# A change to a kernel

A Trainium2 kernel in Tile for eight cores. Each change is traced through the code before it is run; then its result is given, and at the end why.

## The reference

~~~python
import jax, jax.numpy as jnp
from jax import lax
import numpy as np
D_MODEL = 2048
BATCH = 1
SEQ = 256
DEPTH = 1
D_MIX = D_MODEL
CONV_W = D_MIX // 2
CONV_GROUPS = 16
GLA_HEADS = 4
GLA_DV = D_MIX - CONV_W
HEAD_V = GLA_DV // GLA_HEADS
GLA_DK = GLA_DV // 2
HEAD_K = GLA_DK // GLA_HEADS
GATE_RANK = 16
GATE_TAU = 16
CHUNK = 64
CONV_K = 3
D_FF = 5632
EPS = 1e-6
D_IN = 3 * CONV_W + 2 * GLA_DK + 2 * GLA_DV + GATE_RANK
kernel_name = "hybrid_conv_gla_convffn_adaln"
def rmsnorm(x, w):
    x32 = x.astype(jnp.float32)
    y = x32 * lax.rsqrt(jnp.mean(x32 * x32, axis=-1, keepdims=True) + EPS)
    return (y * w.astype(jnp.float32)).astype(x.dtype)
def causal_dwconv3(u, w):
    s = u.shape[1]
    up = jnp.pad(u, ((0, 0), (CONV_K - 1, 0), (0, 0)))
    return up[:, :s] * w[0] + up[:, 1:s + 1] * w[1] + up[:, 2:] * w[2]
def gla_chunked(q, k, v, log_a):
    bsz, s, h, dk = q.shape
    dv = v.shape[-1]
    nc = s // CHUNK
    def to_chunks(t):
        return t.reshape(bsz, nc, CHUNK, h, t.shape[-1]).transpose(1, 0, 3, 2, 4).astype(jnp.float32)
    mask = jnp.tril(jnp.ones((CHUNK, CHUNK), dtype=bool))[None, None, :, :, None]
    def step(state, inp):
        qc, kc, vc, gc = inp
        b = jnp.cumsum(gc, axis=2)
        diff = b[:, :, :, None, :] - b[:, :, None, :, :]
        decay = jnp.exp(jnp.where(mask, diff, -jnp.inf))
        scores = jnp.einsum('bhid,bhjd,bhijd->bhij', qc, kc, decay)
        o = jnp.einsum('bhij,bhje->bhie', scores, vc) + jnp.einsum('bhid,bhde->bhie', qc * jnp.exp(b), state)
        b_last = b[:, :, -1:, :]
        state = jnp.exp(b_last[:, :, 0, :])[..., None] * state + jnp.einsum(
            'bhjd,bhje->bhde', kc * jnp.exp(b_last - b), vc)
        return state, o
    state0 = jnp.zeros((bsz, h, dk, dv), jnp.float32)
    _, o = lax.scan(step, state0, (to_chunks(q), to_chunks(k), to_chunks(v), to_chunks(log_a)))
    return o.transpose(1, 0, 3, 2, 4).reshape(bsz, s, h, dv)
def hybrid_mixer(h, w_in, conv_w, gate_w2, gate_b, gla_norm_w, w_out):
    bsz, s, _ = h.shape
    proj = h @ w_in
    splits = np.cumsum([CONV_W, CONV_W, CONV_W, GLA_DK, GLA_DK, GLA_DV, GLA_DV])
    cb, cc, cx, q, k, v, r, a_lr = jnp.split(proj, splits, axis=-1)
    y_conv = cb * causal_dwconv3(cc * cx, conv_w)
    log_a = jax.nn.log_sigmoid((a_lr @ gate_w2 + gate_b).astype(jnp.float32)) / GATE_TAU
    q = q.reshape(bsz, s, GLA_HEADS, HEAD_K) * (HEAD_K ** -0.5)
    k = k.reshape(bsz, s, GLA_HEADS, HEAD_K)
    v = v.reshape(bsz, s, GLA_HEADS, HEAD_V)
    log_a = log_a.reshape(bsz, s, GLA_HEADS, HEAD_K)
    o = gla_chunked(q, k, v, log_a).astype(h.dtype)
    o = rmsnorm(o, gla_norm_w) * jax.nn.silu(r.reshape(bsz, s, GLA_HEADS, HEAD_V))
    y_gla = o.reshape(bsz, s, GLA_DV)
    return jnp.concatenate([y_conv, y_gla], axis=-1) @ w_out
def conv_ffn(h, w_up, ffn_conv_w, w_down):
    u = causal_dwconv3(h @ w_up, ffn_conv_w)
    g, val = jnp.split(u, 2, axis=-1)
    return (jax.nn.silu(g) * val) @ w_down
def setup_float32(seed: int = 0) -> dict:
    key = jax.random.key(0)
    ks = jax.random.split(key, 20)
    n = jax.random.normal
    f = jnp.float32
    L = DEPTH
    return {
        "x": n(ks[0], (BATCH, SEQ, D_MODEL), f),
        "c": n(ks[1], (BATCH, D_MODEL), f),
        "w_mod": n(ks[2], (L, D_MODEL, 6 * D_MODEL), f) * (0.5 * D_MODEL ** -0.5),
        "b_mod": 0.01 * n(ks[3], (L, 6 * D_MODEL), f),
        "mix_pre_w": 1.0 + 0.05 * n(ks[4], (L, D_MODEL), f),
        "mix_post_w": 1.0 + 0.05 * n(ks[5], (L, D_MODEL), f),
        "w_in": n(ks[6], (L, D_MODEL, D_IN), f) * D_MODEL ** -0.5,
        "conv_w": n(ks[7], (L, CONV_K, CONV_W), f) * CONV_K ** -0.5,
        "gate_w2": n(ks[8], (L, GATE_RANK, GLA_DK), f) * GATE_RANK ** -0.5,
        "gate_b": 0.01 * n(ks[9], (L, GLA_DK), f),
        "gla_norm_w": 1.0 + 0.05 * n(ks[10], (L, HEAD_V), f),
        "w_out": n(ks[11], (L, D_MIX, D_MODEL), f) * D_MIX ** -0.5,
        "ffn_pre_w": 1.0 + 0.05 * n(ks[12], (L, D_MODEL), f),
        "ffn_post_w": 1.0 + 0.05 * n(ks[13], (L, D_MODEL), f),
        "w_up": n(ks[14], (L, D_MODEL, 2 * D_FF), f) * D_MODEL ** -0.5,
        "ffn_conv_w": n(ks[15], (L, CONV_K, 2 * D_FF), f) * CONV_K ** -0.5,
        "w_down": n(ks[16], (L, D_FF, D_MODEL), f) * D_FF ** -0.5,
    }
def reference_float32(x, c, w_mod, b_mod, mix_pre_w, mix_post_w, w_in, conv_w, gate_w2, gate_b, gla_norm_w,
              w_out, ffn_pre_w, ffn_post_w, w_up, ffn_conv_w, w_down):
    c_act = jax.nn.silu(c)
    for l in range(DEPTH):
        mod = (c_act @ w_mod[l] + b_mod[l])[:, None, :]
        sh_m, sc_m, g_m, sh_f, sc_f, g_f = jnp.split(mod, 6, axis=-1)
        h = rmsnorm(x, mix_pre_w[l]) * (1 + sc_m) + sh_m
        y = hybrid_mixer(h, w_in[l], conv_w[l], gate_w2[l], gate_b[l], gla_norm_w[l], w_out[l])
        x = x + g_m * rmsnorm(y, mix_post_w[l])
        h = rmsnorm(x, ffn_pre_w[l]) * (1 + sc_f) + sh_f
        y = conv_ffn(h, w_up[l], ffn_conv_w[l], w_down[l])
        x = x + g_f * rmsnorm(y, ffn_post_w[l])
    return x
_drawn_inputs = setup_float32
def setup_float32(seed=0):
    import zlib
    import numpy as np
    out = dict(_drawn_inputs(seed))
    spreads = {}
    factors = {'b_mod': 3.431,
     'mix_post_w': 3.486,
     'gate_b': 8.0,
     'gla_norm_w': 7.809,
     'ffn_pre_w': 2.985,
     'ffn_post_w': 3.92}
    for name, (base, spread) in spreads.items():
        noise = np.random.default_rng([zlib.crc32(name.encode()), seed]).standard_normal(out[name].shape)
        drawn = base * np.exp(spread * noise) if base else spread * noise
        out[name] = __import__('jax').numpy.asarray(drawn.astype(out[name].dtype))
    for name, factor in factors.items():
        out[name] = (out[name] * factor).astype(out[name].dtype)
    return out
def setup_inputs():
    return {k: jnp.asarray(v).astype(jnp.bfloat16) for k, v in setup_float32(0).items()}
def reference(**inputs):
    out = reference_float32(**{k: v.astype(jnp.float32) for k, v in inputs.items()})
    return jax.tree.map(lambda v: v.astype(jnp.bfloat16), out)
~~~

## The kernel

This version passes the check below. Parts that the changes do not touch are left out, as marked.

~~~python
import numpy as np
import ml_dtypes
import concourse.bass as bass
import concourse.tile as tile
from concourse import mybir
BF = mybir.dt.bfloat16
F32 = mybir.dt.float32
ALU = mybir.AluOpType
ACTF = mybir.ActivationFunctionType
EPS = 1e-6
D = 2048
DFF = 5632
GROUPS = [list(range(8))]
QK_SCALE = 128.0 ** -0.5
def input_shard_spec():
    return {
        "w_out": (None, ("core_a", "core_b", "hbm"), None),
        "w_down": (None, ("core_a", "core_b", "hbm"), None),
    }
def _level_masks():
    j = np.arange(128)[:, None]
    i = np.arange(128)[None, :]
    m = np.zeros((128, 8, 128), np.float32)
    for l in range(7):
        b = 1 << l
        m[:, l + 1, :] = (i // (2 * b) == j // (2 * b)) & ((i // b) % 2 == 1) & ((j // b) % 2 == 0)
    m[:, 0, :] = i == j
    return (m * QK_SCALE).astype(ml_dtypes.bfloat16)
def kernel(tc, ins, outs):
    nc = tc.nc
    out = outs[0]
    V, S, P, G = nc.vector, nc.scalar, nc.tensor, nc.gpsimd
    ET = mybir.EngineType
    ident_d = nc.inline_tensor(np.eye(128, dtype=ml_dtypes.bfloat16), "ident")
# ... lines 35 to 44 left out
    with ExitStack() as es:
        wp = es.enter_context(tc.tile_pool(name="wp", bufs=1))
        t8 = es.enter_context(tc.tile_pool(name="t8", bufs=3))
        cp = es.enter_context(tc.tile_pool(name="cp", bufs=1))
        mp = es.enter_context(tc.tile_pool(name="mp", bufs=2))
        rp = es.enter_context(tc.tile_pool(name="rp", bufs=1))
        ps = es.enter_context(tc.tile_pool(name="ps", bufs=4, space=bass.MemoryType.PSUM))
        mA_rx = rp.tile([128, 8, 4], F32, name="mA_rx")
        mB_rx = rp.tile([128, 8, 2], F32, name="mB_rx")
        mS_rx = rp.tile([128, 8, 2], F32, name="mS_rx")
        mH_rx = rp.tile([128, 8, 2], F32, name="mH_rx")
        mC_rx = rp.tile([128, 8, 2], F32, name="mC_rx")
        y_rx = [rp.tile([128, 8, 256], BF, name=f"y_rx{i}") for i in range(2)]
        h_rx = rp.tile([128, 16, 256], BF, name="h_rx")
        f_rx = [t[:].rearrange("p a b -> p (a b)") for t in y_rx]
# ... lines 60 to 64 left out
        def send(dst, src, **kw):
            sm = next(sems)
            inc = cc.remote_dma_broadcast_einops(dst, src, remote_sem=sm, **kw)
            cc.wait_inc(sm, inc, acquire=[dst])
        def allgather(dst, src):
            send(dst, src, repeat="R p f -> S p R f")
        chain = []
        DEPTH = 3
        SYNC = mybir.DependencyInfo(mybir.DependencyClass.Sync, mybir.DependencyReason.DATA)
        todo = []
        held = []
        def load(dst, src):
            todo.append((dst, src))
        def hold(inst):
            held.append(inst)
        def issue(n=1000):
            for dst, src in todo[:n]:
                i = nc.sync.dma_start(out=dst, in_=src)
                if len(chain) >= DEPTH:
                    tc.add_manual_dep(i.ins, chain[-DEPTH].ins.name, SYNC, reason="pace")
                while held:
                    tc.add_manual_dep(i.ins, held.pop().ins.name, SYNC, reason="send first")
                chain.append(i)
            del todo[:n]
        def small(dst, src):
            return nc.sync.dma_start(out=dst, in_=src)
        epsc = cp.tile([128, 1], F32, name="epsc")
        G.memset(epsc[:], EPS)
        def rsqrt(dst, src, scale=1.0):
            S.activation(dst, src, ACTF.Ln, bias=epsc[0:dst.shape[0], :], scale=scale)
            S.activation(dst, dst, ACTF.Exp, scale=-0.5)
        def bank(tag="b", bufs=None):
            return ps.tile([128, 512], F32, tag=tag, name=tag, **({"bufs": bufs} if bufs else {}))
        def joint():
            S.preload_act_table_set("natural_log_exp_and_others")
        def silu_set():
            S.preload_act_table(ACTF.Silu)
        ident = cp.tile([128, 128], BF, name="ident")
        identf = cp.tile([128, 128], F32, name="identf")
        masks = cp.tile([128, 8, 128], BF, name="masks")
        selt = cp.tile([128, 240], BF, name="selt")
        blkt = cp.tile([128, 128], F32, name="blkt")
        isgla = cp.tile([128, 1], mybir.dt.int32, name="isgla")
        crow = cp.tile([128, 16], BF, name="crow")
        cact = cp.tile([128, 16], BF, name="cact")
        browA = cp.tile([1, 512], BF, name="browA")
        browB = cp.tile([1, 4, 256], BF, name="browB")
        one1 = cp.tile([1, 1], BF, name="one1")
        onesD = cp.tile([128, 128], BF, name="onesD")
        onesH = cp.tile([128, 128], BF, name="onesH")
        vr1 = cp.tile([16, 128], BF, name="vr1")
        vrows = cp.tile([96, 128], BF, name="vrows")
        vecs = cp.tile([128, 96], F32, name="vecs")
        prew = cp.tile([128, 16], F32, name="prew")
        gw = cp.tile([32, 128], BF, name="gw")
        xown = cp.tile([32, 2048], BF, name="xown")
        alr = cp.tile([32, 256], BF, name="alr")
        act = cp.tile([128, 6, 256], BF, name="act")
        wA = wp.tile([128, 16, 512], BF, tag="mAC", name="wA")
        wB = wp.tile([128, 16, 768], BF, tag="mBwd", name="wB")
        win = wp.tile([128, 12544], BF, tag="winwg", name="win")
        wa = win[:, 0:256].rearrange("p (k f) -> p k f", f=16)
        wq = win[:, 256:2304].rearrange("p (k f) -> p k f", f=128)
        wk = win[:, 2304:4352].rearrange("p (k f) -> p k f", f=128)
        w1 = win[:, 4352:8448].rearrange("p (k f) -> p k f", f=256)
        w2 = win[:, 8448:12544].rearrange("p (k f) -> p k f", f=256)
        wout = wp.tile([128, 2, 2048], BF, name="wout")
        x_sb = t8.tile([128, 2, 2048], BF, tag="t8", name="x_sb")
        S_sb = cp.tile([128, 8, 2, 128], BF, name="S_sb")
        V.memset(S_sb[:, 0:2, :, :], 0.0)
        wsrc = S_sb[:, 0:2, :, :].rearrange("p a b c -> p (a b c)")
        def warm(n):
            bd = ps.tile([128, 512], F32, tag="tr", name="warm", bufs=2)
            for _ in range(n):
                P.matmul(bd[:], wsrc[:, 0:128], wsrc, start=True, stop=True)
# ... lines 140 to 144 left out
        S.dma_start(out=crow[:], in_=ins["c"][0].rearrange("(p k) -> p k", k=16))
        S.dma_start(out=ident[:], in_=ident_d[:, :])
# ... lines 147 to 177 left out
        S.dma_start(out=vr1[:], in_=rows("mix_pre_w"))
# ... lines 179 to 186 left out
            def gsmall(dst, src):
                G.dma_start(out=dst, in_=src)
# ... lines 189 to 203 left out
        xn = t8.tile([128, 2, 2048], BF, tag="t8", name="xn")
        sq = t8.tile([128, 2, 2048], BF, tag="t8", name="sq")
        ssx = cp.tile([128, 2], F32, name="ssx")
        rsx = cp.tile([128, 2], F32, name="rsx")
        ssp = cp.tile([128, 2, 2], F32, name="ssp")
        XC = 1152
# ... lines 210 to 217 left out
        xnT = t8.tile([128, 16, 256], BF, tag="t8", name="xnT")
        def mod_cols(w, c0, brow, ncol, krange, acc):
            for k in krange:
                if k == 0:
                    for j in range(ncol):
                        P.matmul(acc[:, j:j + 1], brow(j), one1[:], start=(j == 0), stop=False, skip_group_check=True)
                for j in range(ncol):
                    P.matmul(acc[:, j:j + 1], w[:, k, c0 + j * 128:c0 + (j + 1) * 128], cact[:, k:k + 1],
                             start=False, stop=(k == 15), skip_group_check=True)
        def mod_res(acc, ncol, nm):
            res = cp.tile([128, ncol], F32, name=nm)
            i = (S.copy if nm in ("mB", "mS", "mH") else V.tensor_copy)(res[:], acc[:, 0:ncol])
            return res, i
        warm(20)
        bv1 = ps.tile([128, 16], BF, tag="s", name="trv1", bufs=2)
        P.transpose(bv1[:, 0:16], vr1[:], ident[0:16, 0:16])
        S.copy(prew[:], bv1[:, 0:16])
        accA = bank()
        bA = lambda j: browA[0:1, j * 128:(j + 1) * 128]
        for h in range(2):
            for q in range(4):
                b = ps.tile([128, 4, 128], BF, tag=("tr", "s")[q // 2], name="tr", bufs=2)
                for t in range(4):
                    dt_ = 4 * q + t
                    P.transpose(b[:, t, :], xn[:, h, dt_ * 128:(dt_ + 1) * 128], ident[:])
                dst = xnT[:, 4 * q:4 * q + 4, h * 128:(h + 1) * 128]
                if h == 0 and q % 2 == 1:
                    S.copy(dst, b[:])
                else:
                    V.tensor_copy(dst, b[:])
            if h == 0:
                silu_set()
                S.activation(cact[:], crow[:], ACTF.Silu)
                joint()
        mod_cols(wA, 0, bA, 4, range(0, 16), accA)
        mA, mA_copy = mod_res(accA, 4, "mA")
        allgather(mA_rx[:], mA[:])
        hold(mA_copy)
        smalls()
        def late_vectors():
            bv = ps.tile([128, 96], BF, tag="tr", name="trv", bufs=2)
            P.transpose(bv[:, 0:96], vrows[:], ident[0:96, 0:96])
            V.tensor_copy(vecs[:], bv[:, 0:96])
        xT = cp.tile([128, 2, 2, 8, 16], F32, name="xT")
        def own_x():
            V.tensor_copy(identf[:], ident[:])
            bx = bank()
            for j in range(2):
                for c in range(8):
                    t, pos = 2 * c + j, 8 * j + c
                    P.matmul(bx[:, pos * 32:(pos + 1) * 32], xown[:, t * 128:(t + 1) * 128], ident[0:32, 0:32],
                             start=True, stop=True)
            S.copy(xT[:].rearrange("p h a b c -> p (a b) h c"), bx[:].rearrange("p (q h c) -> p q h c", h=2, c=16))
        warm(8)
        preA = cp.tile([128, 16], F32, name="preA")
        V.scalar_tensor_tensor(preA[:], mA_rx[:, 4:8, :].rearrange("p a b -> p (a b)"), 1.0, prew[:],
                               ALU.add, ALU.mult)
        shm = mA_rx[:, 0:4, :].rearrange("p a b -> p (a b)")
        hT = t8.tile([128, 16, 256], BF, tag="t8", name="hT")
        for t in range(16):
            if t % 3 == 2:
                S.activation(hT[:, t, :], xnT[:, t, :], ACTF.Identity, bias=shm[:, t:t + 1], scale=preA[:, t:t + 1])
            else:
                V.tensor_scalar(hT[:, t, :], xnT[:, t, :], preA[:, t:t + 1], shm[:, t:t + 1], ALU.mult, ALU.add)
        def proj(dst, w, c0, m):
            for k in range(16):
                P.matmul(dst, w[:, k, c0:c0 + m], hT[:, k, :], start=(k == 0), stop=(k == 15))
                yield
        def run(g, n=1000):
            for _ in range(n):
                if next(g, 0) == 0:
                    return
        def seq(*gs):
            for g in gs:
                for _ in g:
                    yield 1
        ba = bank()
        bq = bank()
        qg = proj(bq[:, 0:256], wq, 0, 128)
        for k in range(16):
            for h in range(2):
                P.matmul(ba[:, h * 16:(h + 1) * 16], hT[:, k, h * 128:(h + 1) * 128], wa[:, k, :],
                         start=(k == 0 and h == 0), stop=(k == 15), skip_group_check=True)
            run(qg, 1)
        alt = cp.tile([128, 32], BF, name="alt")
        V.tensor_copy(alt[:], ba[:, 0:32])
        kg = proj(bq[:, 256:512], wk, 0, 128)
        run(kg, 3)
        bat = ps.tile([16, 256], BF, tag="tr", name="bat", bufs=2)
        for h in range(2):
            P.transpose(bat[:, h * 128:(h + 1) * 128], alt[:, h * 16:(h + 1) * 16], ident[:])
        V.tensor_copy(alr[0:16, :], bat[:])
        run(kg, 4)
        bg = bank()
        P.matmul(bg[:, 0:256], gw[0:17, :], alr[0:17, :], start=True, stop=True)
        run(kg)
        z = t8.tile([128, 256], F32, tag="m2", name="z", bufs=6)
        zn = t8.tile([128, 256], F32, tag="m2", name="zn", bufs=6)
        ga = cp.tile([128, 256], F32, name="ga")
        qk = cp.tile([128, 2, 256], BF, name="qk")
        S.copy(qk[:, 0, :], bq[:, 0:256])
        S.activation(z[:], bg[:, 0:256], ACTF.Abs)
        S.activation(zn[:], z[:], ACTF.Exp, scale=-1.0)
        S.activation(zn[:], zn[:], ACTF.Ln, bias=1.0)
        V.scalar_tensor_tensor(ga[:], bg[:, 0:256], 0.0, zn[:], ALU.min, ALU.subtract)
        S.copy(qk[:, 1, :], bq[:, 256:512])
        S.activation(ga[:], ga[:], ACTF.Exp, scale=1.0 / 16)
        b1 = [bank(), None]
        b2 = [bank(), None]
        def projh(b, w, h):
            for t in range(2):
                for k in range(16):
                    P.matmul(b[:, t * 128:(t + 1) * 128], w[:, k, t * 128:(t + 1) * 128],
                             hT[:, k, h * 128:(h + 1) * 128], start=(k == 0), stop=(k == 15))
                    yield 1
        dA = seq(projh(b1[0], w1, 0), projh(b2[0], w2, 0))
        qp = cp.tile([128, 256], BF, name="qp")
        kq = cp.tile([128, 256], BF, name="kq")
        vc = cp.tile([128, 2, 256], BF, name="vc")
        vt = cp.tile([128, 2, 256], BF, name="vt")
        Ts = [ga]
        V.tensor_tensor(qp[:], qk[:, 0, :], ga[:], ALU.mult)
        G.tensor_copy(kq[:], qk[:, 1, :])
        lev = [ps.tile([128, 2, 2, 128], F32, tag="s", name=f"lev{i}", bufs=2) for i in range(4)]
        def smm(l, lhs, rhs):
            for h in range(2):
                P.matmul(lev[l // 2][:, l % 2, h, :], lhs[:, h * 128:(h + 1) * 128],
                         rhs[:, h * 128:(h + 1) * 128], start=True, stop=True)
        def half(h):
            return slice(h * 128, h * 128 + 128)
        def pair_view(b):
            return b[:, 0:256].rearrange("p (t s) -> p t s", t=2)
        def v_tok(h):
            bt = ps.tile([128, 2, 128], BF, tag="tr", name="trvt", bufs=2)
            for t in range(2):
                P.transpose(bt[:, t, :], vc[:, t, half(h)], ident[:])
            S.copy(vt[:, h, :], bt[:].rearrange("p a b -> p (a b)"))
        run(dA, 8)
        smm(0, qk[:, 1, :], qk[:, 0, :])
        for l in range(7):
            if l == 4:
                S.copy(vc[:, :, half(0)], pair_view(b1[0]))
                late_vectors()
            run(dA, 8)
            if l == 6:
                v_tok(0)
            smm(l + 1, kq, qp)
            B = 1 << l
            nb = 256 // (2 * B)
            qv = qp[:].rearrange("p (n t b) -> p n t b", t=2, b=B)
            kv = kq[:].rearrange("p (n t b) -> p n t b", t=2, b=B)
            tv = Ts[l][:].rearrange("p (n t) -> p n t", t=2)
            V.tensor_tensor(qv[:, :, 1, :], qv[:, :, 1, :], tv[:, :, 0].unsqueeze(2).to_broadcast([128, nb, B]), ALU.mult)
            G.tensor_tensor(kv[:, :, 0, :], kv[:, :, 0, :], tv[:, :, 1].unsqueeze(2).to_broadcast([128, nb, B]), ALU.mult)
            if l < 6:
                T2 = cp.tile([128, nb], F32, name=f"T{l}")
                V.tensor_tensor(T2[:], tv[:, :, 0], tv[:, :, 1], ALU.mult)
                Ts.append(T2)
            if l % 2 == 0:
                i = l // 2
                V.tensor_tensor(S_sb[:, 2 * i:2 * i + 2, :, :], lev[i][:],
                                masks[:, 2 * i:2 * i + 2, :].unsqueeze(2).to_broadcast([128, 2, 2, 128]), ALU.mult)
        b1[1], b2[1] = bank(), bank()
        dB = seq(projh(b1[1], w1, 1), projh(b2[1], w2, 1))
        sr = cp.tile([128, 2, 256], BF, name="sr")
        u = t8.tile([128, 2, 256], F32, tag="m2", name="u", bufs=6)
        cv = t8.tile([128, 2, 256], F32, tag="m2", name="cv", bufs=6)
        bos = [bank("s", 2), bank("s", 2)]
        osq = cp.tile([128, 512], BF, name="osq")
        bss = [None, None]
        rso = cp.tile([128, 256], F32, name="rso")
        og = cp.tile([128, 2, 256], BF, name="og")
        yg = cp.tile([128, 2, 256], BF, name="yg")
        y = cp.tile([128, 2, 256], BF, name="y")
        ysend = [t8.tile([128, 8, 16, 16], BF, tag="ys", name=f"ys{i}", bufs=2) for i in range(2)]
        S128 = cp.tile([128, 128], BF, name="S128")
        sg_t = [None, None]
        def conv_in(h):
            hs = half(h)
            V.tensor_tensor(u[:, :, hs], vc[:, :, hs], pair_view(b2[h]), ALU.mult)
            for t in range(2):
                G.tensor_scalar(cv[:, t, hs], u[:, t, hs], vecs[:, 54 + t:55 + t], None, ALU.mult)
        def sigmoid_in(h):
            rc = t8.tile([128, 256], F32, tag="m2", name="rc", bufs=6)
            sg_t[h] = rc
            V.tensor_scalar(rc[:], b2[h][:, 0:256], -1.0, 80.0, ALU.mult, ALU.min)
        def sigmoid(h):
            rc = sg_t[h]
            S.activation(rc[:], rc[:], ACTF.Exp)
            S.activation(rc[:], rc[:], ACTF.Ln, bias=1.0)
            S.activation(rc[:], rc[:], ACTF.Exp, scale=-1.0)
        def conv_mix(h):
            lo, hs = h * 128, half(h)
            for t in range(2):
                for sft, kk in ((1, 1), (2, 0)):
                    a = max(lo, sft)
                    V.scalar_tensor_tensor(cv[:, t, a:lo + 128], u[:, t, a - sft:lo + 128 - sft],
                                           vecs[:, 50 + 2 * kk + t:51 + 2 * kk + t], cv[:, t, a:lo + 128],
                                           ALU.mult, ALU.add)
            V.tensor_tensor(y[:, :, hs], qk[:, :, hs], cv[:, :, hs], ALU.mult)
        def gate_mix(h):
            V.tensor_tensor(sr[:, :, half(h)], pair_view(b2[h]), sg_t[h][:].rearrange("p (t s) -> p t s", t=2), ALU.mult)
            for d in range(2):
                V.scalar_tensor_tensor(og[:, d, half(h)], bos[h][:, d * 128:(d + 1) * 128],
                                       vecs[:, 48 + d:49 + d], sr[:, d, half(h)], ALU.mult, ALU.mult)
        def gla_mix(h):
            hs = half(h)
            V.tensor_tensor(yg[:, :, hs], og[:, :, hs], rso[:, hs].unsqueeze(1).to_broadcast([128, 2, 128]), ALU.mult)
            V.copy_predicated(y[:, :, hs], isgla[:].unsqueeze(2).to_broadcast([128, 2, 128]), yg[:, :, hs])
        def attend(h):
            for d in range(2):
                o_ = bos[h][:, d * 128:(d + 1) * 128]
                for l in range(8):
                    P.matmul(o_, vt[:, h, d * 128:(d + 1) * 128], S_sb[:, l, h, :], start=(l == 0),
                             stop=(l == 7 and h == 0))
                if h == 1:
                    P.matmul(o_, vt[:, 0, d * 128:(d + 1) * 128], S128[:], start=False, stop=True)
            S.activation(osq[:, h * 256:(h + 1) * 256], bos[h][:, 0:256], ACTF.Square)
        def norm(h):
            bss[h] = ps.tile([128, 512], F32, tag="tr", name="bss", bufs=2)
            for d in range(2):
                P.matmul(bss[h][:, 0:128], onesH[:], osq[:, h * 256 + d * 128:h * 256 + (d + 1) * 128],
                         start=(d == 0), stop=(d == 1))
            rsqrt(rso[:, half(h)], bss[h][:, 0:128])
        def w_out(h, qs, on_act):
            for q in qs:
                b = ps.tile([128, 512], F32, tag="tr", name="wob", bufs=2) if q % 2 else bank()
                for a in range(4):
                    pos = 4 * q + a
                    dt_ = 2 * (pos % 8) + pos // 8
                    for f in range(2):
                        P.matmul(b[:, a * 128:(a + 1) * 128], wout[:, f, dt_ * 128:(dt_ + 1) * 128], y[:, f, half(h)],
                                 start=(f == 0), stop=(f == 1))
                dst = ysend[h][:, :, 4 * q:4 * q + 4, :].rearrange("p r a t -> p a r t")
                src = b[:].rearrange("p (a r t) -> p a r t", a=4, t=16)
                i = (S.copy if q in on_act else V.tensor_copy)(dst, src)
            return i
        def y_send(h):
            send(y_rx[h][:], ysend[h][:].rearrange("p r a b -> p r (a b)"), rearrange="R p S f -> S p R f")
        def mod_ag(c0, q, nm, rx, tag):
            acc = ps.tile([128, 512], F32, tag=tag, name="acc" + nm, bufs=2)
            mod_cols(wB, c0, lambda j: browB[0:1, q, j * 128:(j + 1) * 128], 2, range(16), acc)
            res, _ = mod_res(acc, 2, nm)
            allgather(rx[:], res[:])
        sigmoid_in(0)
        conv_in(0)
        sigmoid(0)
        b128 = bank()
        P.matmul(b128[:, 0:128], kq[:, 0:128], qp[:, 128:256], start=True, stop=True)
        V.tensor_scalar(S128[:], b128[:, 0:128], QK_SCALE, None, ALU.mult)
        run(dB, 8)
        attend(0)
        run(dB, 8)
        norm(0)
        conv_mix(0)
        gate_mix(0)
        run(dB, 16)
        S.copy(vc[:, :, half(1)], pair_view(b1[1]))
        run(dB, 16)
        mod_ag(0, 0, "mB", mB_rx, "tr")
        run(dB)
        v_tok(1)
        gla_mix(0)
        conv_in(1)
        sigmoid_in(1)
        w_out(0, (0, 1), (0, 1))
        sigmoid(1)
        hold(w_out(0, (2, 3), ()))
        y_send(0)
        attend(1)
        mod_ag(256, 2, "mS", mS_rx, "tr")
        norm(1)
        conv_mix(1)
        gate_mix(1)
        gla_mix(1)
        own_x()
        wdn = wp.tile([128, 6, 2048], BF, tag="mBwd", name="wdn")
        wug = wp.tile([128, 16, 704], BF, tag="winwg", name="wug")
        wuv = wp.tile([128, 16, 704], BF, name="wuv")
        wC = wp.tile([128, 16, 256], BF, tag="mAC", name="wC")
# ... lines 498 to 505 left out
        for f in range(5):
            load(wdn[:, f, :], wd[f * 128:(f + 1) * 128, :])
        load(wdn[64:128, 5, :], wd[640:704, :])
        issue(1)
        small(selt[:], sel_d[:, :])
        small(blkt[:], blk_d[:, :])
        small(browB[:, 3, :], bmod[:, bass.ds(pid * 256 + 10240, 256)])
        v3 = lambda ap: ap.rearrange("p (a b) -> p a b", b=16)
        bc_d = lambda t_: t_[:].rearrange("p a b -> p (a b)").unsqueeze(2).to_broadcast([128, 16, 16])
        bc_t = lambda ap: ap.unsqueeze(1).to_broadcast([128, 16, 16])
        jc = lambda ap: ap.rearrange("p c j -> p j c")
        vjc = lambda c0: vecs[:, c0:c0 + 16].rearrange("p (c j) -> p j c", j=2)
        gm = cp.tile([128, 2, 8], F32, name="gm")
        f2A = cp.tile([128, 2, 8], F32, name="f2A")
        shf = cp.tile([128, 2, 8], F32, name="shf")
        x1 = [cp.tile([128, 16, 16], F32, name=f"x1{h}") for h in range(2)]
        x1t = [cp.tile([128, 256], F32, name=f"x1t{h}") for h in range(2)]
        def square(src, tag):
            s2 = cp.tile([128, 16, 16], BF, name=f"s2{tag}")
            S.activation(s2[:], src, ACTF.Square)
            return s2
        def rms(s2, tag):
            bs = bank()
            for t in range(16):
                P.matmul(bs[:, 0:16], onesD[:], s2[:, t, :], start=(t == 0), stop=(t == 15))
            rs = cp.tile([128, 16], F32, name=f"rs{tag}")
            rsqrt(rs[:], bs[:, 0:16])
            return rs
        def y_sum(h):
            b = bank()
            for s in range(8):
                P.matmul(b[:, 0:256], ident[:], y_rx[h][:, s, :], start=(s == 0), stop=(s == 7))
            s2 = square(v3(b[:, 0:256]), f"y{h}")
            V.tensor_tensor(x1[h][:], v3(b[:, 0:256]), bc_d(gm), ALU.mult)
            return s2
        def x_mid(h, ry):
            X = x1[h][:]
            V.tensor_tensor(X, X, bc_t(ry[:]), ALU.mult)
            i = V.tensor_tensor(X, X, xT[:, h, :, :, :].rearrange("p a b c -> p (a b) c"), ALU.add)
            return square(X, f"x{h}"), i
        def h_out(h, r2):
            h2 = t8.tile([128, 16, 16], F32, tag="m2", name="h2", bufs=6)
            h2b = cp.tile([128, 16, 16], BF, name=f"h2b{h}")
            V.tensor_tensor(h2[:], x1[h][:], bc_d(f2A), ALU.mult)
            V.tensor_tensor(h2[:], h2[:], bc_t(r2[:]), ALU.mult)
            V.tensor_tensor(h2b[:], h2[:], bc_d(shf), ALU.add)
            allgather(hh_rx[h], h2b[:].rearrange("p a b -> p (a b)"))
        V.tensor_tensor(gm[:], jc(mB_rx[:]), vjc(0), ALU.mult)
        V.scalar_tensor_tensor(f2A[:], jc(mS_rx[:]), 1.0, vjc(16), ALU.add, ALU.mult)
        sy = y_sum(0)
        w_out(1, (0, 1), (0,))
        ry = rms(sy, "y0")
        sx, xi = x_mid(0, ry)
        w_out(1, (2, 3), (2,))
        y_send(1)
        issue(4)
        hold(xi)
        mod_ag(512, 1, "mH", mH_rx, "s")
        rx = rms(sx, "x0")
        V.tensor_copy(shf[:], jc(mH_rx[:]))
        h_out(0, rx)
        sy = y_sum(1)
        ry = rms(sy, "y1")
        sx, _ = x_mid(1, ry)
        rx = rms(sx, "x1")
        h_out(1, rx)
        issue()
        silu_set()
        kpos = lambda k: (k % 2) * 8 + k // 2
        def hk(k, h=None):
            p_ = kpos(k)
            r_ = slice(0, 16) if h is None else slice(8 * h, 8 * h + 8)
            return h_rx[:, r_, p_ * 16:(p_ + 1) * 16]
        def conv_tile(b, vcol, step_, nm):
            wv = [vecs[:, vcol + step_ * i:vcol + step_ * i + 1] for i in range(3)]
            a_ = mp.tile([128, 256], F32, name=nm)
            S.activation(a_[:], b, ACTF.Copy, scale=wv[2])
            V.scalar_tensor_tensor(a_[:, 1:], b[:, 0:255], wv[1], a_[:, 1:], ALU.mult, ALU.add)
            V.scalar_tensor_tensor(a_[:, 2:], b[:, 0:254], wv[0], a_[:, 2:], ALU.mult, ALU.add)
            return a_
        def gate(t, bg_, bv_):
            ag = conv_tile(bg_, 56 + t, 5, "ag")
            av = conv_tile(bv_, 71 + t, 5, "av")
            sg = mp.tile([128, 256], F32, name="sg")
            S.activation(sg[:], ag[:], ACTF.Silu)
            V.tensor_tensor(act[:, t, :], sg[:], av[:], ALU.mult)
        up_banks = {}
        def up_alloc(t, tags):
            up_banks[t] = [ps.tile([128, 512], F32, tag=g, name="up", bufs=4 if g == "b" else 2) for g in tags]
        def up_mm(t, k, h=None):
            lo, n = (0, 256) if h is None else (h * 128, 128)
            for half_, w in ((0, wug), (1, wuv)):
                P.matmul(up_banks[t][half_][:, lo:lo + n], w[:, k, t * 128:(t + 1) * 128], hk(k, h),
                         start=(k == 0 and lo == 0), stop=(k == 15), skip_group_check=True)
        def up_gate(t):
            gate(t, up_banks[t][0][:, 0:256], up_banks[t][1][:, 0:256])
# ... lines 602 to 621 left out
        sg = mp.tile([128, 256], F32, name="sg")
# ... lines 623 to 642 left out
        fsend = [t8.tile([128, 2048], BF, tag="ys", name=f"fs{c}", bufs=2) for c in range(2)]
        gfB = cp.tile([128, 256], F32, name="gfB")
        dbank = {}
        def down_mm(h, c, fs, first, last):
            if first:
                dbank[h, c] = bank()
            b = dbank[h, c]
            for n, f in enumerate(fs):
                P.matmul(b[:], act[:, f, h * 128:(h + 1) * 128], wdn[:, f, c * 512:(c + 1) * 512],
                         start=(first and n == 0), stop=(last and n == len(fs) - 1))
        def down_out(h, c):
            b = dbank[h, c]
            m = c * 512 + 256
            V.tensor_copy(fsend[h][:, c * 512:m], b[:, 0:256])
            return S.copy(fsend[h][:, m:(c + 1) * 512], b[:, 256:512])
        def down(h, c):
            down_mm(h, c, range(6), True, True)
            return down_out(h, c)
        def fx(h, c0, c1):
            send(f_rx[h][:, c0 * 512:c1 * 512], fsend[h][:, c0 * 512:c1 * 512], rearrange="R (S t) f -> S (R t) f")
        gfp = cp.tile([128, 2, 8], F32, name="gfp")
        gfl = t8.tile([128, 2, 8, 16], F32, tag="m2", name="gfl", bufs=6)
        V.tensor_tensor(gfp[:], jc(mC_rx[:]), vjc(32), ALU.mult)
        V.tensor_copy(gfl[:], gfp[:].unsqueeze(3).to_broadcast([128, 2, 8, 16]))
        def gfprep():
            bgf = bank()
            for j in range(2):
                P.matmul(bgf[:, j * 128:(j + 1) * 128], gfl[:, j, :, :].rearrange("p c t -> p (c t)"), identf[:],
                         start=True, stop=True)
            S.copy(gfB[:], bgf[:, 0:256])
        def zsum(h, b, cs):
            for c in cs:
                P.matmul(b[:, 0:256], selt[:, 112 - c * 16:240 - c * 16], f_rx[h][:, c * 256:(c + 1) * 256],
                         start=(c == 0), stop=(c == 7))
        def final_a(h, bz):
            fsq = cp.tile([128, 256], BF, name=f"fsq{h}")
            ssf = cp.tile([128, 1], F32, name=f"ssf{h}")
            S.activation(fsq[:], bz[:, 0:256], ACTF.Square, accum_out=ssf[:])
            zg = t8.tile([128, 256], F32, tag="m2", name="zg", bufs=6)
            V.tensor_tensor(zg[:], bz[:, 0:256], gfB[:], ALU.mult)
            return ssf, zg
        def final_b(h, ssf, zg, parts):
            bst = bank()
            P.matmul(bst[:, 0:1], blkt[:], ssf[:], start=True, stop=True)
            rsf = cp.tile([128, 1], F32, name=f"rsf{h}")
            rsqrt(rsf[:], bst[:, 0:1], 1.0 / D)
            fin = cp.tile([128, 256], BF, name=f"fin{h}")
            V.scalar_tensor_tensor(fin[:], zg[:], rsf[:], x1t[h][:], ALU.mult, ALU.add)
            o_rx = hh_rx[h]
            n = 8 // parts
# ... lines 693 to 696 left out
            def store(after):
                for i in range(parts):
                    cs = slice(i * n, i * n + n)
                    st = (nc.sync, nc.scalar)[i].dma_start(
                        out=out[0, h * 128:(h + 1) * 128, i * n * 256:(i + 1) * n * 256].rearrange(
                            "t (c f) -> t c f", c=n),
                        in_=o_rx[:, cs, :])
                    if after is not None:
                        tc.add_manual_dep(st.ins, after.ins.name, SYNC, reason="exchange first")
# ... lines 706 to 737 left out
~~~

## The check

Each version is built for the chip and then run in the instruction-level simulator with its race detector on. The run must end, and the outputs must be finite and agree with the reference within bounds. A version can fail by a data race, a semaphore race, a deadlock, NaN or inf, wrong values, a read of memory that it has not written, or a refusal by the build. The simulator fills memory that was never written with NaN and refuses most reads of bytes that still belong to an earlier tile. Tile gives a tile its slot at its first write; tiles of one tag take their slots in the order in which the code first writes them, while other ready work may be reordered; a deadlock over slots is found when the kernel is built. The race detector takes semaphore waits and drains, with what follows from them, as order. Queue order serves between TensorE's matmuls and transposes, except in the row-tile case below; on another engine it does not order a compute instruction's write after an earlier compute instruction's read, whatever the distance. It also counts as data races, when nothing orders them, two engines on one PSUM bank and 32-partition quadrant, reads included; two matmuls from different row tiles of one tiling mode into one bank and quadrant; and two Pool instructions in which different Q7 cores both read or both write the same 16 partitions, the cores being counted from each operand's start partition. A wait on an engine's compute instruction covers its earlier compute instructions. Most reads of SBUF or PSUM bytes last written under another tensor's name are refused, padding included.

## Change 1, to the kernel above

~~~diff
--- before.py
+++ after.py
@@ -232,6 +232,8 @@
         bv1 = ps.tile([128, 16], BF, tag="s", name="trv1", bufs=2)
         P.transpose(bv1[:, 0:16], vr1[:], ident[0:16, 0:16])
         S.copy(prew[:], bv1[:, 0:16])
+        silu_set()
+        S.activation(cact[:], crow[:], ACTF.Silu)
         accA = bank()
         bA = lambda j: browA[0:1, j * 128:(j + 1) * 128]
         for h in range(2):
@@ -241,14 +243,13 @@
                     dt_ = 4 * q + t
                     P.transpose(b[:, t, :], xn[:, h, dt_ * 128:(dt_ + 1) * 128], ident[:])
                 dst = xnT[:, 4 * q:4 * q + 4, h * 128:(h + 1) * 128]
-                if h == 0 and q % 2 == 1:
+                if h == 1 and q % 2 == 1:
                     S.copy(dst, b[:])
                 else:
                     V.tensor_copy(dst, b[:])
             if h == 0:
-                silu_set()
-                S.activation(cact[:], crow[:], ACTF.Silu)
-                joint()
+                V.tensor_copy(identf[:], ident[:])
+        joint()
         mod_cols(wA, 0, bA, 4, range(0, 16), accA)
         mA, mA_copy = mod_res(accA, 4, "mA")
         allgather(mA_rx[:], mA[:])
@@ -260,7 +261,6 @@
             V.tensor_copy(vecs[:], bv[:, 0:96])
         xT = cp.tile([128, 2, 2, 8, 16], F32, name="xT")
         def own_x():
-            V.tensor_copy(identf[:], ident[:])
             bx = bank()
             for j in range(2):
                 for c in range(8):
@@ -268,7 +268,7 @@
                     P.matmul(bx[:, pos * 32:(pos + 1) * 32], xown[:, t * 128:(t + 1) * 128], ident[0:32, 0:32],
                              start=True, stop=True)
             S.copy(xT[:].rearrange("p h a b c -> p (a b) h c"), bx[:].rearrange("p (q h c) -> p q h c", h=2, c=16))
-        warm(8)
+        warm(3)
         preA = cp.tile([128, 16], F32, name="preA")
         V.scalar_tensor_tensor(preA[:], mA_rx[:, 4:8, :].rearrange("p a b -> p (a b)"), 1.0, prew[:],
                                ALU.add, ALU.mult)
@@ -293,24 +293,28 @@
                     yield 1
         ba = bank()
         bq = bank()
+        bk = bank()
         qg = proj(bq[:, 0:256], wq, 0, 128)
-        for k in range(16):
+        def alr_mm(k):
             for h in range(2):
                 P.matmul(ba[:, h * 16:(h + 1) * 16], hT[:, k, h * 128:(h + 1) * 128], wa[:, k, :],
                          start=(k == 0 and h == 0), stop=(k == 15), skip_group_check=True)
+        for k in range(8):
+            alr_mm(k)
             run(qg, 1)
+        for k in range(8, 16):
+            alr_mm(k)
         alt = cp.tile([128, 32], BF, name="alt")
         V.tensor_copy(alt[:], ba[:, 0:32])
-        kg = proj(bq[:, 256:512], wk, 0, 128)
-        run(kg, 3)
+        run(qg, 4)
         bat = ps.tile([16, 256], BF, tag="tr", name="bat", bufs=2)
         for h in range(2):
             P.transpose(bat[:, h * 128:(h + 1) * 128], alt[:, h * 16:(h + 1) * 16], ident[:])
         V.tensor_copy(alr[0:16, :], bat[:])
-        run(kg, 4)
+        run(qg)
         bg = bank()
         P.matmul(bg[:, 0:256], gw[0:17, :], alr[0:17, :], start=True, stop=True)
-        run(kg)
+        run(proj(bk[:, 0:256], wk, 0, 128))
         z = t8.tile([128, 256], F32, tag="m2", name="z", bufs=6)
         zn = t8.tile([128, 256], F32, tag="m2", name="zn", bufs=6)
         ga = cp.tile([128, 256], F32, name="ga")
@@ -320,24 +324,31 @@
         S.activation(zn[:], z[:], ACTF.Exp, scale=-1.0)
         S.activation(zn[:], zn[:], ACTF.Ln, bias=1.0)
         V.scalar_tensor_tensor(ga[:], bg[:, 0:256], 0.0, zn[:], ALU.min, ALU.subtract)
-        S.copy(qk[:, 1, :], bq[:, 256:512])
         S.activation(ga[:], ga[:], ACTF.Exp, scale=1.0 / 16)
-        b1 = [bank(), None]
-        b2 = [bank(), None]
-        def projh(b, w, h):
-            for t in range(2):
-                for k in range(16):
+        kq = cp.tile([128, 256], BF, name="kq")
+        S.copy(kq[:], bk[:, 0:256])
+        S.copy(qk[:, 1, :], bk[:, 0:256])
+        silu_set()
+        b1 = [bank(), bank()]
+        b2 = [bank(), bank()]
+        def projh(b, w, h, k0):
+            for k in range(k0, k0 + 8):
+                for t in range(2):
                     P.matmul(b[:, t * 128:(t + 1) * 128], w[:, k, t * 128:(t + 1) * 128],
-                             hT[:, k, h * 128:(h + 1) * 128], start=(k == 0), stop=(k == 15))
+                             hT[:, k, h * 128:(h + 1) * 128], start=(k == 0 and t == 0), stop=(k == 15),
+                             skip_group_check=True)
                     yield 1
-        dA = seq(projh(b1[0], w1, 0), projh(b2[0], w2, 0))
+        pv = [[projh(b1[h], w1, h, k0) for k0 in (0, 8)] for h in range(2)]
+        pr = [[projh(b2[h], w2, h, k0) for k0 in (0, 8)] for h in range(2)]
         qp = cp.tile([128, 256], BF, name="qp")
-        kq = cp.tile([128, 256], BF, name="kq")
         vc = cp.tile([128, 2, 256], BF, name="vc")
         vt = cp.tile([128, 2, 256], BF, name="vt")
         Ts = [ga]
         V.tensor_tensor(qp[:], qk[:, 0, :], ga[:], ALU.mult)
-        G.tensor_copy(kq[:], qk[:, 1, :])
+        T0 = cp.tile([128, 128], F32, name="T0")
+        gav = ga[:].rearrange("p (n t) -> p n t", t=2)
+        G.tensor_tensor(T0[:], gav[:, :, 0], gav[:, :, 1], ALU.mult)
+        Ts.append(T0)
         lev = [ps.tile([128, 2, 2, 128], F32, tag="s", name=f"lev{i}", bufs=2) for i in range(4)]
         def smm(l, lhs, rhs):
             for h in range(2):
@@ -352,13 +363,15 @@
             for t in range(2):
                 P.transpose(bt[:, t, :], vc[:, t, half(h)], ident[:])
             S.copy(vt[:, h, :], bt[:].rearrange("p a b -> p (a b)"))
-        run(dA, 8)
-        smm(0, qk[:, 1, :], qk[:, 0, :])
+        slots = [(), (pv[0][0],), (pv[0][0],), (pv[1][0],), (pv[0][1],), (pv[0][1],), (pr[0][0],)]
+        smm(0, kq[:], qk[:, 0, :])
         for l in range(7):
-            if l == 4:
+            for g in slots[l]:
+                run(g, 8)
+            if l == 3:
+                late_vectors()
+            if l == 5:
                 S.copy(vc[:, :, half(0)], pair_view(b1[0]))
-                late_vectors()
-            run(dA, 8)
             if l == 6:
                 v_tok(0)
             smm(l + 1, kq, qp)
@@ -369,7 +382,7 @@
             tv = Ts[l][:].rearrange("p (n t) -> p n t", t=2)
             V.tensor_tensor(qv[:, :, 1, :], qv[:, :, 1, :], tv[:, :, 0].unsqueeze(2).to_broadcast([128, nb, B]), ALU.mult)
             G.tensor_tensor(kv[:, :, 0, :], kv[:, :, 0, :], tv[:, :, 1].unsqueeze(2).to_broadcast([128, nb, B]), ALU.mult)
-            if l < 6:
+            if 0 < l < 6:
                 T2 = cp.tile([128, nb], F32, name=f"T{l}")
                 V.tensor_tensor(T2[:], tv[:, :, 0], tv[:, :, 1], ALU.mult)
                 Ts.append(T2)
@@ -377,8 +390,6 @@
                 i = l // 2
                 V.tensor_tensor(S_sb[:, 2 * i:2 * i + 2, :, :], lev[i][:],
                                 masks[:, 2 * i:2 * i + 2, :].unsqueeze(2).to_broadcast([128, 2, 2, 128]), ALU.mult)
-        b1[1], b2[1] = bank(), bank()
-        dB = seq(projh(b1[1], w1, 1), projh(b2[1], w2, 1))
         sr = cp.tile([128, 2, 256], BF, name="sr")
         u = t8.tile([128, 2, 256], F32, tag="m2", name="u", bufs=6)
         cv = t8.tile([128, 2, 256], F32, tag="m2", name="cv", bufs=6)
@@ -395,8 +406,6 @@
         def conv_in(h):
             hs = half(h)
             V.tensor_tensor(u[:, :, hs], vc[:, :, hs], pair_view(b2[h]), ALU.mult)
-            for t in range(2):
-                G.tensor_scalar(cv[:, t, hs], u[:, t, hs], vecs[:, 54 + t:55 + t], None, ALU.mult)
         def sigmoid_in(h):
             rc = t8.tile([128, 256], F32, tag="m2", name="rc", bufs=6)
             sg_t[h] = rc
@@ -408,15 +417,21 @@
             S.activation(rc[:], rc[:], ACTF.Exp, scale=-1.0)
         def conv_mix(h):
             lo, hs = h * 128, half(h)
+            for t, E in ((1, G), (0, V)):
+                E.tensor_scalar(cv[:, t, hs], u[:, t, hs], vecs[:, 54 + t:55 + t], None, ALU.mult)
             for t in range(2):
                 for sft, kk in ((1, 1), (2, 0)):
                     a = max(lo, sft)
                     V.scalar_tensor_tensor(cv[:, t, a:lo + 128], u[:, t, a - sft:lo + 128 - sft],
                                            vecs[:, 50 + 2 * kk + t:51 + 2 * kk + t], cv[:, t, a:lo + 128],
                                            ALU.mult, ALU.add)
+        def conv_out(h):
+            hs = half(h)
             V.tensor_tensor(y[:, :, hs], qk[:, :, hs], cv[:, :, hs], ALU.mult)
         def gate_mix(h):
-            V.tensor_tensor(sr[:, :, half(h)], pair_view(b2[h]), sg_t[h][:].rearrange("p (t s) -> p t s", t=2), ALU.mult)
+            if h == 1:
+                V.tensor_tensor(sr[:, :, half(h)], pair_view(b2[h]), sg_t[h][:].rearrange("p (t s) -> p t s", t=2),
+                                ALU.mult)
             for d in range(2):
                 V.scalar_tensor_tensor(og[:, d, half(h)], bos[h][:, d * 128:(d + 1) * 128],
                                        vecs[:, 48 + d:49 + d], sr[:, d, half(h)], ALU.mult, ALU.mult)
@@ -459,35 +474,36 @@
             mod_cols(wB, c0, lambda j: browB[0:1, q, j * 128:(j + 1) * 128], 2, range(16), acc)
             res, _ = mod_res(acc, 2, nm)
             allgather(rx[:], res[:])
-        sigmoid_in(0)
+        run(pr[0][0])
+        run(pr[0][1])
+        S.activation(sr[:, :, half(0)], pair_view(b2[0]), ACTF.Silu)
+        joint()
         conv_in(0)
-        sigmoid(0)
-        b128 = bank()
+        conv_mix(0)
+        attend(0)
+        run(pv[1][1])
+        norm(0)
+        b128 = bank("s", 2) if False else ps.tile([128, 512], F32, tag="tr", name="b128", bufs=2)
         P.matmul(b128[:, 0:128], kq[:, 0:128], qp[:, 128:256], start=True, stop=True)
-        V.tensor_scalar(S128[:], b128[:, 0:128], QK_SCALE, None, ALU.mult)
-        run(dB, 8)
-        attend(0)
-        run(dB, 8)
-        norm(0)
-        conv_mix(0)
         gate_mix(0)
-        run(dB, 16)
+        conv_out(0)
+        gla_mix(0)
+        S.activation(S128[:], b128[:, 0:128], ACTF.Copy, scale=QK_SCALE)
+        run(pr[1][0])
         S.copy(vc[:, :, half(1)], pair_view(b1[1]))
-        run(dB, 16)
-        mod_ag(0, 0, "mB", mB_rx, "tr")
-        run(dB)
-        v_tok(1)
-        gla_mix(0)
+        w_out(0, (0, 1), (0, 1))
+        hold(w_out(0, (2, 3), (2,)))
+        y_send(0)
+        run(pr[1][1])
         conv_in(1)
         sigmoid_in(1)
-        w_out(0, (0, 1), (0, 1))
         sigmoid(1)
-        hold(w_out(0, (2, 3), ()))
-        y_send(0)
+        v_tok(1)
+        conv_mix(1)
+        mod_ag(0, 0, "mB", mB_rx, "tr")
         attend(1)
-        mod_ag(256, 2, "mS", mS_rx, "tr")
         norm(1)
-        conv_mix(1)
+        conv_out(1)
         gate_mix(1)
         gla_mix(1)
         own_x()
@@ -506,7 +522,7 @@
         for f in range(5):
             load(wdn[:, f, :], wd[f * 128:(f + 1) * 128, :])
         load(wdn[64:128, 5, :], wd[640:704, :])
-        issue(1)
+        issue()
         small(selt[:], sel_d[:, :])
         small(blkt[:], blk_d[:, :])
         small(browB[:, 3, :], bmod[:, bass.ds(pid * 256 + 10240, 256)])
@@ -551,17 +567,16 @@
             V.tensor_tensor(h2b[:], h2[:], bc_d(shf), ALU.add)
             allgather(hh_rx[h], h2b[:].rearrange("p a b -> p (a b)"))
         V.tensor_tensor(gm[:], jc(mB_rx[:]), vjc(0), ALU.mult)
-        V.scalar_tensor_tensor(f2A[:], jc(mS_rx[:]), 1.0, vjc(16), ALU.add, ALU.mult)
         sy = y_sum(0)
+        mod_ag(256, 2, "mS", mS_rx, "tr")
+        ry = rms(sy, "y0")
         w_out(1, (0, 1), (0,))
-        ry = rms(sy, "y0")
         sx, xi = x_mid(0, ry)
+        rx = rms(sx, "x0")
         w_out(1, (2, 3), (2,))
         y_send(1)
-        issue(4)
-        hold(xi)
         mod_ag(512, 1, "mH", mH_rx, "s")
-        rx = rms(sx, "x0")
+        V.scalar_tensor_tensor(f2A[:], jc(mS_rx[:]), 1.0, vjc(16), ALU.add, ALU.mult)
         V.tensor_copy(shf[:], jc(mH_rx[:]))
         h_out(0, rx)
         sy = y_sum(1)
@@ -569,7 +584,6 @@
         sx, _ = x_mid(1, ry)
         rx = rms(sx, "x1")
         h_out(1, rx)
-        issue()
         silu_set()
         kpos = lambda k: (k % 2) * 8 + k // 2
         def hk(k, h=None):
@@ -672,8 +686,10 @@
             S.copy(gfB[:], bgf[:, 0:256])
         def zsum(h, b, cs):
             for c in cs:
-                P.matmul(b[:, 0:256], selt[:, 112 - c * 16:240 - c * 16], f_rx[h][:, c * 256:(c + 1) * 256],
-                         start=(c == 0), stop=(c == 7))
+                i = c // 2
+                o = 112 - 16 * (c % 2)
+                P.matmul(b[32 * i:32 * i + 32, 0:256], selt[:, o:o + 32], f_rx[h][:, c * 256:(c + 1) * 256],
+                         start=(c % 2 == 0), stop=(c % 2 == 1), tile_position=(0, 32 * i))
         def final_a(h, bz):
             fsq = cp.tile([128, 256], BF, name=f"fsq{h}")
             ssf = cp.tile([128, 1], F32, name=f"ssf{h}")
~~~

### Trace

1. Hunks in order.
 - cact Silu moves before the transposes. The xnT copies swap engines by half. The identf copy moves up from own_x.
 - `warm(8)` becomes `warm(3)`.
 - New bank `bk` (tag "b") takes the k projection. The alr matmuls go through `alr_mm`.
 - `kq` is written by `S.copy` from bk. `b1`, `b2` are four banks created at once. `projh` takes `k0`, covers 8 k values and swaps its loops. `pv`, `pr` hold eight generators. T0 is made on Pool.
 - A `slots` table replaces `run(dA, 8)`. `dB` is removed.
 - conv_in loses its tensor_scalars to conv_mix, and conv_out splits off. gate_mix makes sr only for h == 1.
 - The middle sequence is reordered. sr half 0 uses Silu, b128 goes to tag "tr", S128 is written by ScalarE.
 - `issue(1)` becomes `issue()`, with later issues removed. mS, f2A and rms move.
 - zsum uses 32-column tiles with tile_position.

2. cact: crow is loaded by `S.dma_start(out=crow[:]...)` earlier, and mod_cols reads cact after the Silu. `joint()` follows before any Exp or Ln. Copies in between sit in every set, as the Trainium skill's ScalarE page says of the filler functions. identf is written once, before gfprep reads it. Closed.

3. Tag "b", four slots, by first write: accA 0, ba 1, bq 2, bg 3, bk 0 (accA was read by mod_res), b1[0] 1 (ba was read by alt), b1[1] 2 (bq was read by the qk copy), b2[0] 3 (bg was read by Abs and the ga op), b2[1] 0 (bk was read by two S.copy). Then w_out(0) q=0 needs the slot of b1[0], read by the vc copy at l == 5, and q=2 that of b2[0], read by the Silu into sr and by conv_in(0) before it. No slot waits on a later PE instruction. Closed by the vc copy at l == 5 and `conv_in(0)` preceding `w_out(0, (0, 1), (0, 1))`.

4. k and q: qg has 16 steps. The loop runs 8, then `run(qg, 4)`, then `run(qg)` finishes. `proj` yields None, and None == 0 is false, so run continues. The k projection runs whole. kq is written by ScalarE, read by smm(0), then altered by Pool at l = 0; Tile orders both. T0 reads ga after its Exp, and Ts[1] is T0; `0 < l < 6` appends Ts[2] to Ts[6]. Seven entries serve l = 0..6.

5. projh flags: at k = 0, t = 0 has start and clears the bank's bits; t = 1 has start False and overwrites, since its columns' bits are clear. This agrees with the Trainium skill's PSUM page on first_mm clearing the whole 2 KiB bank. For k0 = 8 nothing starts, so it accumulates. Order within a bank holds if the k0 = 0 generator is begun before the k0 = 8 one.

6. Are all steps of each generator run? `yield 1` stands at the indentation of `P.matmul`, inside `for t in range(2)`, so each generator has 8 × 2 = 16 steps. `run(g, 8)` calls next eight times, giving 8 matmuls, k0 to k0+3.
 - l = 0: none.
 - l = 1 and 2: pv[0][0], 8 + 8 = 16, complete.
 - l = 3: pv[1][0], 8 only, k = 0..3.
 - l = 4 and 5: pv[0][1], 16, complete before the vc half 0 copy.
 - l = 6: pr[0][0], 8.

7. Who runs the rest? Later calls are `run(pr[0][0])` (its other 8), `run(pr[0][1])`, `run(pv[1][1])`, `run(pr[1][0])`, `run(pr[1][1])`. No line names pv[1][0] again, and slots holds it once. Its last 8 steps, k = 4..7 for both t, are never issued. So b1[1] receives k = 0..3 and 8..15, which is 12 of 16 k tiles.

8. Does the old code offer a reason for the count? dA had 2 × 32 = 64 steps, and `run(dA, 8)` ran 1 + 7 = 8 times, 64 in all. The step size of 8 there matched a 64-step sequence; here 8 is half a generator. The count does not close.

9. Consequence: all columns of b1[1] were written by t = 0 and t = 1 at k = 0, so the data are finite and no unwritten memory is read. `S.copy(vc[:, :, half(1)], pair_view(b1[1]))` takes a sum lacking 512 of 2048 contraction terms. On the conv cores that is the convolution's input for tokens 128..255, through conv_in(1); on the GLA cores it is v for those tokens, through v_tok(1) and attend(1). A quarter of the sum's variance is missing, a relative error near 0.5, in y for half of the tokens. It goes on through w_out, the norm, the residual and the FFN. The build sees nothing.

10. Remaining places. The tail of conv_mix(1) reads u half 0, written by conv_in(0). vecs come from late_vectors at l = 3, before conv_mix. `sr` half 0 is written by the Silu before gate_mix(0). Tag "tr": bss, b128, w_out's odd banks, bt and the mB accumulator are each read before the second next one. bos[0] takes a slot after lev[2] is read at l = 4. Fine.

11. `issue()` now traces wdn loads (tag mBwd) ahead of the wB reads in mod_ag mS and mH. Could that deadlock? wdn takes its slot when wB is released, after mod_ag mH; mod_ag reads browB rows 1 and 2, not row 3, which is loaded behind wdn. Nothing printed makes the mH matmuls wait on a wdn load. Lines 498 to 505 are left out, and so is the queue that the remote sends use, so a small doubt stays.

12. zsum: for c = 2i + r the old stationary column for output 32i + m' is 112 − 16(2i + r) + 32i + m' = 112 − 16r + m', equal to `o + m'`. Output partitions 32i match tile_position (0, 32i); start clears only its own quadrant. These are column tiles, not row tiles, so one bank is allowed. Whether selt is zero elsewhere in its band is in left-out lines.

13. Weighing: the missing k = 4..7 of pv[1][0] is met on every schedule and gives finite, wrong numbers for tokens 128..255. The wdn order is a possibility only. The forecast is a run that ends, with outputs outside the bounds.

Verdict before the run: it gives wrong values (chance of passing: 3 in 100).

### Result

The version gave wrong values.

~~~text
AssertionError: relative error 3.001619e-01 > 2e-2
assert 0.30016194763448195 < 0.02
~~~

## Trying a fix

Steps 6 to 9 found this fault. The relative error 3.001619e-01 against 2e-2 fits b1[1] lacking k = 4..7: `slots` runs pv[1][0] for 8 of its 16 steps and no later line resumes it before `S.copy(vc[:, :, half(1)], pair_view(b1[1]))`.

~~~diff
--- before.py
+++ after.py
@@ -482,4 +482,5 @@
         conv_mix(0)
         attend(0)
+        run(pv[1][0])
         run(pv[1][1])
         norm(0)
~~~

The added line issues the 8 remaining matmuls, k = 4..7 for both t, without a start flag, so all 16 k tiles reach b1[1] before the vc copy. The other seven generators already run to their end. No tile, slot or wait on a new buffer is added. The remaining risk is a second value fault hidden by this one, chiefly in zsum, whose callers and selt contents are not printed; its column arithmetic agrees with the old form. Chance of passing: 88 in 100.

The patched version passed the check.

The pass confirms that the eight undrawn matmuls were the whole of the failure that this check sees; the patched version was not run on a chip. The patch cures the fault and gives up no part of the change; it only adds matmuls that the sum needs. A second `(pv[1][0],)` entry in `slots`, at l = 4 for instance, would also have drawn them. The forecast's doubt about `zsum` rested on left-out lines, and the check found no fault there.

## Why change 1 failed

The rule comes from the code: a Python generator emits only the matmuls that are drawn from it, and `run(g, 8)` draws at most eight. Before the change `run(dB)`, without a count, drained whatever the counted calls had left of `dB`, and the eight calls on `dA` came to its full length. A chip would compute the same short sum, since the matmuls are absent from the program.

The trace in hindsight. Steps 6 and 7 decided it: 16 steps in the generator, 8 drawn, no later call. Steps 8 and 9 recount correctly.

Step 10 misplaces one read: the columns of `conv_mix(1)` that read `u` half 0 are its first ones, which read columns 126 and 127, not its tail. Its count of the "tr" slots holds: there are two slots, and each reader is written before the second next tile. The S128 copy, which reads b128, stands after `gla_mix(0)` but ahead of the `q = 3` bank of `w_out(0, (2, 3), (2,))`, which takes that slot.

The pass of the patched version, which keeps `issue()` and the new `zsum`, settles the doubts of steps 11 and 12 for the simulator. Step 11 leaned on lines left out and step 12 on the left-out contents of `selt`.

To carry over. When a change cuts a sequence into generators drawn in counted portions, count each generator's yields and add up every `run` on it to its last use: a remainder that is never drawn drops matmuls from the sum, and the build need not object.
